# A change to a kernel

A Trainium2 kernel in raw Bass. Each change is traced through the code before it is run; then its result is given, and at the end why.

## The inputs

From the reference program:

~~~python
D_MODEL = 1024
BATCH = 1
SEQ = 256
DEPTH = 1
DEC_BATCH = 1
DEC_SEQ = 512
PAST_LEN = 128
GRID_W = 64
MIX_WIDTH = D_MODEL
NA_HEADS = 8
NA_HEAD_DIM = 64
NA_WIDTH = NA_HEADS * NA_HEAD_DIM
NA_ROWS = 8
NA_COLS = 16
RET_HEADS = 4
RET_HEAD_DIM = 128
RET_WIDTH = RET_HEADS * RET_HEAD_DIM
RET_CHUNK = 128
ROPE_BASE = 10000.0
IN_COLS = 3 * NA_WIDTH + 4 * RET_WIDTH
PEER_HEADS = 8
PEER_QDIM = 256
PEER_HALF = PEER_QDIM // 2
N_KEYS = 128
N_EXPERTS = N_KEYS * N_KEYS
PEER_TOPK = 16
PEER_BLOCK = 128
EPS = 1e-6
kernel_name = 'hymba_na_retnet_peer_encoder'
_drawn_inputs = setup_inputs
def setup_inputs(seed: int = 0) -> dict:
    key = jax.random.key(seed)
    ks = jax.random.split(key, 16)
    f32 = jnp.float32
    base = 1.0 - 2.0 ** (-5.0 - jnp.arange(RET_HEADS, dtype=f32))
    logit = jnp.log(base) - jnp.log1p(-base)
    return {
        'x_prompt': jax.random.normal(ks[0], (BATCH, SEQ, D_MODEL), f32),
        'x_sample': jax.random.normal(ks[1], (DEC_BATCH, DEC_SEQ, D_MODEL), f32),
        'norm1_g': 1.0 + 0.02 * jax.random.normal(ks[2], (DEPTH, D_MODEL), f32),
        'w_in': jax.random.normal(ks[3], (DEPTH, D_MODEL, IN_COLS), f32) * D_MODEL ** -0.5,
        'na_rpb': 0.1 * jax.random.normal(ks[4], (DEPTH, NA_HEADS, 2 * NA_ROWS - 1, 2 * NA_COLS - 1), f32),
        'ret_decay_fwd': logit[None, :] + 0.1 * jax.random.normal(ks[5], (DEPTH, RET_HEADS), f32),
        'ret_decay_bwd': logit[None, :] + 0.1 * jax.random.normal(ks[6], (DEPTH, RET_HEADS), f32),
        'ret_norm_g': 1.0 + 0.02 * jax.random.normal(ks[7], (DEPTH, RET_WIDTH), f32),
        'w_out': jax.random.normal(ks[8], (DEPTH, MIX_WIDTH, D_MODEL), f32) * MIX_WIDTH ** -0.5,
        'norm2_g': 1.0 + 0.02 * jax.random.normal(ks[9], (DEPTH, D_MODEL), f32),
        'peer_w_q': jax.random.normal(ks[10], (DEPTH, D_MODEL, PEER_HEADS * PEER_QDIM), f32) * D_MODEL ** -0.5,
        'peer_sub_keys': jax.random.normal(ks[11], (DEPTH, PEER_HEADS, 2, N_KEYS, PEER_HALF), f32) * PEER_HALF ** -0.5,
        'peer_u': jax.random.normal(ks[12], (DEPTH, N_EXPERTS, D_MODEL), f32) * D_MODEL ** -0.5,
        'peer_v': 0.5 * jax.random.normal(ks[13], (DEPTH, N_EXPERTS, D_MODEL), f32),
        'final_g': 1.0 + 0.02 * jax.random.normal(ks[14], (D_MODEL,), f32),
    }
def setup_inputs(seed=0):
    import zlib
    import numpy as np
    out = dict(_drawn_inputs(seed))
    spreads = {}
    factors = {}
    for name, (base, spread) in spreads.items():
        noise = np.random.default_rng([zlib.crc32(name.encode()), seed]).standard_normal(out[name].shape)
        drawn = base * np.exp(spread * noise) if base else spread * noise
        out[name] = __import__('jax').numpy.asarray(drawn.astype(out[name].dtype))
    for name, factor in factors.items():
        out[name] = (out[name] * factor).astype(out[name].dtype)
    return out
~~~

## The kernel

This version passes the check below. Parts that the changes do not touch are left out, as marked.

~~~python
import math
from contextlib import ExitStack
import concourse.bass as bass
import numpy as np
from concourse import mybir
F32 = mybir.dt.float32
F32R = mybir.dt.float32r
U32 = mybir.dt.uint32
ALU = mybir.AluOpType
ACT = mybir.ActivationFunctionType
AX = mybir.AxisListType
P = 128
D_MODEL = 1024
SEQ, DEC_SEQ = 256, 512
NT = (SEQ + DEC_SEQ) // P
TOK = NT * P
HALF = TOK // 2
TPH = NT // 2
KD = D_MODEL // P
GRID_W = 64
NA_HEADS, NA_DIM, NA_COLS, NA_ROWS = 8, 64, 16, 8
RET_HEADS, RET_DIM = 4, 128
WIDTH = 512
PEER_HEADS, TOPK, N_KEYS = 8, 16, 128
EPS = 1e-6
SEQS = [(0, SEQ // P), (SEQ // P, DEC_SEQ // P)]
C_NA_QK, C_NA_V, C_RET_QK, C_RET_V, C_RET_G, C_OUT, C_WQ, C_END = 0, 8, 12, 20, 24, 28, 36, 52
RING = 4
AHEAD = 3
BAND_ROWS = 14
DIFF = 896
EARLY_ROWS = [6] * NT + [4]
EARLY = sum(EARLY_ROWS)
STORES = 4
# ... lines 35 to 48 left out
def encoder_program(nc, a):
    KB = 1024
    base0 = -(-nc.sbuf_base // 32) * 32
    ctx = ExitStack()
    with ctx:
# ... lines 54 to 59 left out
        ht_hi = sb("ht_hi", 0, [P, KD, TOK], F32R)
        ht_lo = sb("ht_lo", 24 * KB, [P, KD, TOK], F32R)
        at = 48 * KB
        small = {}
        for name, cols in (("ident", 128), ("iota", 128), ("g1", KD), ("g2", KD), ("dec_f", 4), ("dec_b", 4),
                           ("lg", 8), ("lgt", 40), ("ssq", 3 * NT), ("ms", 3 * NT), ("rms", 3 * NT),
                           ("rstd", 3 * NT), ("mx", UNITS), ("nmx", UNITS), ("psum_", UNITS), ("prec", UNITS),
                           ("winmask", GRID_W)):
# ... lines 68 to 72 left out
        mix = sb("mix", A0, [P, NT, D_MODEL])
        x2 = sb("x2", A0, [P, NT, D_MODEL])
# ... lines 75 to 78 left out
        na_qk = sb("na_qk", R0, [P, 8, TOK])
        ret_v = sb("ret_v", R0, [P, NT, WIDTH])
        ret_gate = sb("ret_gate", R0 + 12 * KB, [P, NT, WIDTH])
        ret_qk = sb("ret_qk", R0 + 24 * KB, [P, 8, TOK])
        x_again = sb("x_again", R0 + 24 * KB, [P, NT, D_MODEL])
        W0 = R0 + 48 * KB
        h_tile = sb("h_tile", W0, [P, 2, D_MODEL])
# ... lines 86 to 93 left out
        dmat = sb("dmat", W0 + 16 * KB, [P, 2, DIFF])
# ... lines 95 to 104 left out
        q_t = sb("q_t", R0, [P, 16, TOK])
# ... lines 106 to 137 left out
        act_g = sb("act_g", W0 + 3 * KB, [P, 2, HALF])
        w_f = sb("w_f", W0 + 6 * KB, [P, 2, HALF])
        w_hi = sb("w_hi", W0 + 9 * KB, [P, 2, HALF], F32R)
        w_lo = sb("w_lo", W0 + 12 * KB, [P, 2, HALF], F32R)
        v_lo = sb("v_lo", W0 + 15 * KB, [P, 4, 1024], F32R)
# ... lines 143 to 160 stand in the diff
        gate_in = [S["g_in0"], S["g_in1"]]
        act_in, early_out = [S["act_in0"], S["act_in1"]], [S["early_out0"], S["early_out1"]]
        ITERS, EARLY_ITERS = N_KEYS // 4, EARLY // 4
# ... lines 164 to 171 left out
        def tile_cols(t):
            return slice(t * P, (t + 1) * P)
        def half_cols(m):
            return slice(m * HALF, (m + 1) * HALF)
        def is_token_major(c):
# ... lines 177 to 187 stand in the diff
        for h, q in ret_units:
            att_first.append(att_first[-1] + SEQS[q][1])
        block = ctx.enter_context(nc.Block())
# ... lines 191 to 207 stand in the diff
            def load_u(row, par):
                sp.dma_start(raw[:, par, :], a["experts"][row, 0]).then_inc(u_in[par], 16)
            def load_v(row, par):
                sp.dma_start(raw[:, 2 + par, :], a["experts"][row, 1]).then_inc(v_in[par], 16)
            for par in range(2):
                sp.wait_ge(S["lo_ready"], C_END - RING + par + 1)
                load_u(par, par)
            for t in range(1, NT):
                sp.wait_ge(S["s_evac"], 4 * t + 4)
# ... lines 217 to 222 stand in the diff
            load_scores(1)
            def store_gates(t, first, n, done):
                sp.dma_start(a["gates"][bass.ds(first, n), :, tile_cols(t)].rearrange("i j t -> j i t"),
                             stage[:, bass.ds(first, n)]).then_inc(done, 16)
            PART = N_KEYS // STORES
# ... lines 228 to 244 left out
                    sp.wait_ge(S["tk_first"], 4 * t + 4)
                    load_scores(t + 1)
# ... lines 247 to 252 stand in the diff
                sp.wait_ge(early_out[m], 16 * EARLY)
            def load_gates(i, e, par):
                sp.dma_start(g_in[:, par, :], a["gates"][row_of(i, e), :, half_cols(half_of(e))]
# ... lines 256 to 260 left out
            sp.wait_ge(S["g_first"], 16)
            sp.wait_ge(S["g_out"], 16 * GATE_STORES)
            for e in range(2):
                load_gates(0, e, e)
# ... lines 265 to 273 stand in the diff
                if not (end and e >= 6):
                    sp.wait_ge(S["w_ready"], i * 8 + (e + 1))
# ... lines 276 to 281 left out
                if par == 1 and not (end and not early):
                    sp.wait_ge(S["v_lo"], row + 1)
# ... lines 284 to 298 stand in the diff
            for e in range(8):
                step(EARLY_ITERS - 1, e, early=e < 6)
# ... lines 301 to 305 left out
            for t in range(NT):
                sp.wait_ge(S["y_out"], t + 1)
                sp.dma_start(a["y"][t], x2[:, t, :]).then_inc(S["late_in"], 16)
            sp.wait_ge(S["late_in"], 16 * NT)
        @block.gpsimd
        def _(pool):
            steps = Steps(pool, S["pool_step"])
            steps.add(pool.memset(s["ident"][:, :], 0.0))
            pool.iota(s["iota"][:, :], [[1, P]], base=0, channel_multiplier=0,
                      allow_small_or_imprecise_dtypes=True).then_inc(S["pool_const"], 1)
            steps.settle()
            pool.affine_select(out=s["ident"][:, :], in_=s["ident"][:, :], compare_op=ALU.not_equal, fill=1.0,
                               base=0, pattern=[[-1, P]], channel_multiplier=1).then_inc(S["pool_const"], 1)
            for dst, src in ((s["g1"], a["g1"]), (s["g2"], a["g2"]), (s["winmask"], a["winmask"])):
                pool.dma_start(dst[:, :], src).then_inc(S["const_in"], 16)
            pool.dma_start(s["dec_f"][:, :], a["dec_f"].partition_broadcast(P)).then_inc(S["const_in"], 16)
            pool.dma_start(s["dec_b"][:, :], a["dec_b"].partition_broadcast(P)).then_inc(S["const_in"], 16)
            pool.wait_ge(S["const_in"], 80)
# ... lines 324 to 333 left out
            for dst, src in ((cos, a["cos"]), (sin, a["sin"]), (diff, a["diff"]), (perm, a["perm"])):
                pool.dma_start(dst[:, :], src).then_inc(S["mid_in"], 16)
            pool.dma_start(ngain[:, :], a["ret_norm"].partition_broadcast(P)).then_inc(S["mid_in"], 16)
            pool.wait_ge(S["mid_in"], 80)
            pool.wait_ge(S["t_evac"], 32)
            for r in range(16):
                if r >= 2:
                    pool.wait_ge(S["rot_done"], r - 1)
                pool.tensor_tensor(rot_cos[:, r % 2], ret_qk[:, r // 2, half_cols(r % 2)],
                                   cos[:, half_cols(r % 2)], ALU.mult).then_inc(S["rot_c"], 1)
            for t in range(NT):
                pool.wait_ge(S["gate_silu"], t + 1)
                pool.tensor_tensor(ret_gate[:, t], ret_gate[:, t], ngain[:, :], ALU.mult
                                   ).then_inc(S["gate_ready"], 1)
            pool.wait_ge(S["src_ready"], 3 * NT)
            pool.wait_ge(S["tr_done"], 3 * NT)
            pool.dma_start(keys_t[:, :, :], a["keys"]).then_inc(S["keys_in"], 16)
            def decode(t):
                pool.wait_ge(S["tk_pos"], t + 1)
                keys = tif[:, t % 2].rearrange("p (h two) k -> p h two k", two=2)
                for k, one in enumerate((one1, one2)):
                    o4 = one[:, :, :].rearrange("p (h k) j -> p h k j", h=PEER_HEADS)
                    pool.tensor_tensor(o4, o4, keys[:, :, k, None, :].broadcast_to([P, PEER_HEADS, TOPK, TOPK]),
                                       ALU.mult).then_inc(S["one_ready"], 1)
            def hold(ready, n):
                pool.wait_ge(ready, n)
# ... lines 360 to 366 left out
            def lo(which, row, par, slot):
                hold(S[which + "_hi"], row + 1)
                hi_part, lo_part = split[which]
                pool.tensor_tensor(lo_part[:, slot], raw[:, par if which == "u" else 2 + par],
                                   hi_part[:, slot].bitcast(F32), ALU.subtract).then_inc(S[which + "_lo"], 1)
            def gated(t):
                with pool.Fori(0, P // (4 * HOT)) as i:
                    for k in range(HOT):
                        hold(S["hot_ready"], i * HOT + (32 * t + k + 1))
                        pool.tensor_tensor(hot_a[:, k], hot_a[:, k],
                                           idx_t[:, 2, t % 2, bass.ds(i * (4 * HOT) + 4 * k, 4), None
                                                 ].broadcast_to([P, 4, P]), ALU.mult).then_inc(S["hot_gated"], 1)
# ... lines 379 to 398 left out
            pool.wait_ge(S["g_first"], 16 * STORES)
# ... lines 400 to 410 left out
        def _(act):
            def hi(c):
                act.wait_ge(raw_in[c % RING], 16 * (c // RING + 1))
# ... lines 414 to 462 stand in the diff
                act.wait_ge(S["v_done"], t + 1)
                act.activation(mix[:, t, WIDTH:], ps[:, 2 + t, :], ACT.Copy).then_inc(S["v_evac"], 1)
            for n in range(UNITS + 2):
                if n < UNITS:
                    L = SEQS[seq_of(n % NT)][1] * P
# ... lines 468 to 487 left out
            for g in range(2):
                for c in range(C_RET_V + 4 * g, C_RET_G + 4 * g):
                    if c + AHEAD < C_OUT:
                        hi(c + AHEAD)
                for t in range(NT):
                    act.wait_ge(S["v_done"], NT * (g + 1) + t + 1)
                    if g == 0:
# ... lines 495 to 504 stand in the diff
                               ps[:, 6 + r % 2, 0:n * P].rearrange("p (t e) -> p t e", t=n),
# ... lines 506 to 523 stand in the diff
            def early_row(i, par, first, last):
                for m in range(2):
# ... lines 526 to 548 left out
            def hi(which, par, n, slot):
                act.wait_ge((u_in if which == "u" else v_in)[par], n)
                act.activation(split[which][0][:, slot], raw[:, par if which == "u" else 2 + par], ACT.Copy
                               ).then_inc(S[which + "_hi"], 1)
            row = 0
            for t, rows in enumerate(EARLY_ROWS):
# ... lines 555 to 566 left out
                else:
                    act.wait_ge(S["tk_diff"], t + 1)
                    act.activation(gexp[:, t % 2], gexp[:, t % 2], ACT.Exp).then_inc(S["tk_exp"], 1)
                if t >= 2:
                    act.wait_ge(S["g_out"], 16 * (STORES * (t - 1) if t < NT else GATE_STORES))
# ... lines 572 to 575 left out
            def step(i, e, early, end=False):
# ... lines 577 to 585 left out
                act.activation(w_hi[:, par], w_f[:, par], ACT.Copy).then_inc(S["w_hi_ready"], 1)
# ... lines 587 to 594 left out
            act.wait_ge(S["g_first"], 16 * STORES)
# ... lines 596 to 600 left out
            with act.Fori(EARLY_ITERS, ITERS - 1) as i:
                for e in range(8):
# ... lines 603 to 609 stand in the diff
                for k, (l, r) in enumerate(((lhs[0], rhs[0]), (lhs[0], rhs[1]), (lhs[1], rhs[0]))):
# ... lines 611 to 629 stand in the diff
                    if n >= 2:
                        pe.wait_ge(S["t_evac"], n - 1)
                for e in range(8 * part, 8 * part + 8):
# ... lines 633 to 639 stand in the diff
                g, cc, sl = v_group(c), c % 4, c % RING
                pe.wait_ge(S["lo_ready"], c + 1)
                for t in range(NT):
                    for kk in range(2):
                        k, cols = 2 * cc + kk, slice(kk * 512, kk * 512 + 512)
                        last = exact(ps[:, 2 + t, :], (ht_hi[:, k, tile_cols(t)], ht_lo[:, k, tile_cols(t)]),
                                     (sp_hi[:, sl, cols], sp_lo[:, sl, cols]), k == 0, k == KD - 1)
                    if cc == 3:
                        last.then_inc(S["v_done"], 1)
# ... lines 649 to 657 stand in the diff
            for c in range(C_NA_V, C_RET_QK):
                v_chunk(c)
            pe.wait_ge(S["t_evac"], 2 * C_NA_V)
            pe.wait_ge(S["v_evac"], NT)
            for n in range(UNITS + 2):
                if n < UNITS:
                    h, t = n // NT, n % NT
                    t0, nt = SEQS[seq_of(t)]
                    part = slice(64 * (h % 2), 64 * (h % 2) + 64)
# ... lines 667 to 671 left out
                if 1 <= n <= UNITS:
                    u = n - 1
                    nt = SEQS[seq_of(u % NT)][1]
# ... lines 675 to 681 left out
                if n >= 2:
                    u = n - 2
                    h, t = u // NT, u % NT
                    t0, nt = SEQS[seq_of(t)]
# ... lines 686 to 688 left out
                    for k in range(nt):
                        last = pe.matmul(ps[:, 6 + u % 2, 0:NA_DIM], na_pt[:, u % 2, tile_cols(k)],
                                         mix[:, t0 + k, WIDTH + h * NA_DIM:WIDTH + (h + 1) * NA_DIM],
                                         start=k == 0, stop=k == nt - 1)
                    last.then_inc(S["na_summed"], 1)
# ... lines 694 to 706 stand in the diff
                    pe.matmul(ps[:, r % 2, 0:HALF], perm[:, :], ret_qk[:, r // 2, half_cols(r % 2)],
# ... lines 708 to 722 stand in the diff
                    pe.wait_ge(S["ret_copied"], r - 1)
                for t in range(nt):
                    for k in range(nt):
                        last = pe.matmul(ps[:, 6 + r % 2, tile_cols(t)], att[:, r % 2, k, tile_cols(t)],
# ... lines 727 to 741 stand in the diff
            def turn_choice(t):
                pe.wait_ge(S["tk_chosen"], t + 1)
# ... lines 744 to 746 left out
                    last = pe.transpose(ps[:, 6, tile_cols(k)], chosen[:, k, :], s["ident"][:, :])
# ... lines 748 to 783 left out
            pe.wait_ge(S["t_evac"], 64)
# ... lines 785 to 813 left out
            def add_experts(i, e):
# ... lines 815 to 817 left out
                for t in range(TPH):
                    w = (w_hi[:, par, tile_cols(t)], w_lo[:, par, tile_cols(t)])
                    if par == 0 and positive(i * 12 + (3 * (e // 2) - 2 + t)):
                        pe.wait_ge(S["y_added"], i * 12 + (3 * (e // 2) - 2 + t))
                    for c in range(2):
                        cols = slice(c * 512, c * 512 + 512)
# ... lines 824 to 842 left out
        def _(dve):
            steps = Steps(dve, S["dve_step"])
            def lo(c):
# ... lines 846 to 857 stand in the diff
                src, col = (mix, t) if n == 0 else (x2, NT + t)
                tt = n * NT + t
                if t >= 2:
                    dve.wait_ge(S["tr_done"], tt - 1)
                dve.tensor_scalar(h_tile[:, t % 2], src[:, t, :], s["rstd"][:, col:col + 1], None, ALU.mult
                                  ).then_inc(S["src_ready"], 1)
            def turned_lo(n, t, gain):
                tt = n * NT + t
                dve.wait_ge(S["hi_evac"], tt + 1)
                bank = 2 + 2 * (tt % 2)
                for k in range(KD):
# ... lines 869 to 879 stand in the diff
                dve.wait_ge(S["const_in"], 80)
                for k, src in enumerate((s["dec_f"], s["dec_b"])):
                    steps.add(dve.tensor_copy(d[:, 4 * k:4 * k + 4], src[:, :]))
                steps.settle()
                dve.tensor_scalar(y, d, -1.0, None, ALU.mult).then_inc(S["dve_step"], 1)
# ... lines 885 to 904 left out
                steps.add(dve.tensor_tensor(acc, acc, z, ALU.mult))
                steps.add(dve.tensor_scalar(y, d, 0.0, None, ALU.min))
                steps.settle()
# ... lines 908 to 921 stand in the diff
                lo(c + AHEAD)
            for c in range(C_NA_V, C_RET_QK):
                lo(c + AHEAD)
            for n in range(UNITS + 2):
# ... lines 926 to 944 left out
                if n >= 2:
# ... lines 946 to 951 left out
                    dve.tensor_scalar(mix[:, t, h * NA_DIM:(h + 1) * NA_DIM], ps[:, 6 + u % 2, 0:NA_DIM],
                                      s["prec"][:, u:u + 1], None, ALU.mult).then_inc(S["na_out"], 1)
                if n < UNITS and n % 6 == 1:
                    lo(C_RET_QK + n // 6 + AHEAD)
            dve.wait_ge(S["mid_in"], 80)
            for c in range(C_RET_V, C_OUT):
                if c + AHEAD < C_OUT:
                    lo(c + AHEAD)
                for r in (2 * (c - C_RET_V), 2 * (c - C_RET_V) + 1):
                    dve.wait_ge(S["rot_mm"], r + 1)
                    dve.tensor_tensor(rot_sin[:, r % 2], ps[:, r % 2, 0:HALF], sin[:, half_cols(r % 2)],
                                      ALU.mult).then_inc(S["rot_s"], 1)
# ... lines 964 to 967 left out
            def decay_argument(h):
                steps.add(dve.tensor_scalar(back[:, :], diff[:, :], 0.0, s["lg"][:, 4 + h:5 + h], ALU.min, ALU.mult))
                steps.add(dve.tensor_scalar(dmat[:, h % 2], diff[:, :], 0.0, s["lg"][:, h:h + 1], ALU.max, ALU.mult))
                steps.settle()
                dve.tensor_tensor(dmat[:, h % 2], dmat[:, h % 2], back[:, :], ALU.add
# ... lines 973 to 985 stand in the diff
                for k in range(nt):
                    dve.wait_ge(S["ret_qk_done"], att_first[r] + k + 1)
                    off = 384 - k * P
# ... lines 989 to 994 stand in the diff
                last.then_inc(S["ret_stat"], 1)
            dve.wait_ge(S["ret_stat"], len(ret_units))
            for k in range(NT * RET_HEADS):
# ... lines 998 to 1000 left out
            dve.tensor_scalar(ret_rs[:, :], mv[:, :, 1], EPS, None, ALU.add).then_inc(S["ret_var"], 1)
            dve.wait_ge(S["ret_sd"], 1)
            steps.add(dve.reciprocal(ret_rs[:, :], ret_std[:, :]))
            steps.settle()
            dve.wait_ge(S["ret_copied"], len(ret_units))
            dve.wait_ge(S["gate_ready"], NT)
            for t in range(NT):
                for h in range(RET_HEADS):
                    o = mix[:, t, WIDTH + h * P:WIDTH + (h + 1) * P]
                    k = t * RET_HEADS + h
                    last = dve.tensor_scalar(o, o, mv[:, k, 0:1], ret_rs[:, k:k + 1], ALU.subtract, ALU.mult)
                steps.add(last)
# ... lines 1013 to 1034 stand in the diff
            for c in range(C_WQ, C_END - AHEAD):
                lo(c + AHEAD)
            def best_keys(t):
# ... lines 1038 to 1133 left out
            dve.wait_ge(S["lo_ready"], C_END)
# ... lines 1135 to 1156 left out
            def add_sums(i, e):
                if isinstance(i, int) and i == 0:
                    dve.wait_ge(x2_in[half_of(e + 7)], 16)
                for t in range(TPH):
# ... lines 1161 to 1164 left out
                    last.then_inc(S["y_added"], 1)
            def step(i, e, early):
# ... lines 1167 to 1174 left out
                dve.tensor_tensor(w_f[:, par], act_g[:, par], g_in[:, par], ALU.mult).then_inc(S["w_ready"], 1)
# ... lines 1176 to 1185 left out
            with dve.Fori(EARLY_ITERS, ITERS - 1) as i:
                for e in range(8):
                    step(i, e, False)
# ... lines 1189 to 1197 stand in the diff
def shape_constants():
    f = np.float32
# ... lines 1200 to 1225 left out
    cut = [w[:, 512 * k:512 * k + 512] for k in range(7)]
# ... lines 1227 to 1243 left out
def kernel(**inputs):
# ... lines 1245 to 1248 left out
    for name, v in laid_out(**{k: np.asarray(x) for k, x in inputs.items()}).items():
        arrays[f"in_{name}"] = v
        aps[name] = nc.dram_tensor(f"in_{name}", v.shape, mybir.dt.from_np(v.dtype), kind="ExternalInput").ap()
    aps["gates"] = nc.dram_tensor("gates", (N_KEYS, N_KEYS, TOK), F32, kind="Internal").ap()
    aps["early"] = nc.dram_tensor("early", (EARLY, 2, P, HALF), F32, kind="Internal").ap()
    aps["scores"] = nc.dram_tensor("scores", (NT, P, 16, N_KEYS), F32, kind="Internal").ap()
    aps["x2_park"] = nc.dram_tensor("x2_park", (P, NT, D_MODEL), F32, kind="Internal").ap()
    aps["y"] = nc.dram_tensor("out_y", (NT, P, D_MODEL), F32, kind="ExternalOutput").ap()
# ... lines 1257 to 1260 left out
~~~

## The check

Each version is built for the chip and then run in the instruction-level simulator with its race detector on. The run must end, and the outputs must be finite and agree with the reference within bounds. A version can fail by a data race, a semaphore race, a deadlock, NaN or inf, wrong values, a read of memory that it has not written, or a refusal by the build. The simulator fills memory that was never written with NaN and refuses most reads of bytes that still belong to an earlier tile.

## Change 1, to the kernel above

~~~diff
--- before.py
+++ after.py
@@ -143,18 +143,19 @@
         split = {"u": (u_hi, u_lo), "v": (v_hi, v_lo)}
         ps = ctx.enter_context(nc.psum_tensor("ps", [P, 8, 512], F32))
         S = {n: sem(n) for n in (
-            "pool_const", "const_in", "x_in", "mid_in", "late_in", "raw_in0", "raw_in1", "raw_in2", "raw_in3",
+            "pool_const", "const_in", "x_in0", "x_in1", "mid_in", "late_in", "raw_in0", "raw_in1", "raw_in2", "raw_in3",
             "hi_ready", "lo_ready", "v_used", "ss_done", "ms_ready", "rms_ready", "src_ready", "tr_done",
             "hi_evac", "lo_evac", "t_done", "t_evac", "v_done", "v_evac", "band_in0", "band_in1", "band_ready",
             "na_scored", "na_max", "na_exp", "na_turned", "na_copied", "na_summed", "na_out",
             "rot_mm", "rot_c", "rot_s", "rot_done", "decay_arg", "decay_ready", "ret_qk_done", "ret_att",
-            "ret_o", "ret_stat", "ret_copied", "ret_var", "ret_sd", "gate_silu", "gate_ready", "xa_in",
+            "ret_o", "na_tr", "na_hi", "na_lo", "ret_stat", "ret_copied", "ret_var", "ret_sd", "gate_silu", "gate_ready", "xa_in",
             "dve_step", "pool_step", "sc_done", "tk_first", "tk_second", "tk_diff", "tk_exp", "tk_pos",
             "one_ready", "tk_chosen", "idx_turned", "idx_ready", "x2_out", "hot_ready", "hot_gated",
             "gate_mm", "gate_evac", "g_out", "g_first", "x2_in0", "x2_in1", "s_evac", "park0", "park1", "s_in", "keys_in", "fg_in", "lg_arg", "pool_pass", "lg_exp",
             "u_in0", "u_in1", "v_in0", "v_in1", "g_in0", "g_in1", "act_in0", "act_in1", "early_out0", "early_out1", "u_hi", "u_lo", "v_hi", "v_lo",
             "a_done", "gelu_done", "w_ready", "w_hi_ready", "w_lo_ready", "y_done", "y_added", "y_out")}
         raw_in = [S[f"raw_in{i}"] for i in range(RING)]
+        x_in = [S["x_in0"], S["x_in1"]]
         band_in = [S["band_in0"], S["band_in1"]]
         park, x2_in = [S["park0"], S["park1"]], [S["x2_in0"], S["x2_in1"]]
         u_in, v_in = [S["u_in0"], S["u_in1"]], [S["v_in0"], S["v_in1"]]
@@ -177,11 +178,16 @@
             return C_NA_V <= c < C_RET_QK or C_RET_V <= c < C_WQ
         def t_index(c):
             return c if c < C_NA_V else c - 4 if c < C_RET_V else c - 20
+        def t_number(c, m):
+            k = t_index(c)
+            return 2 * k + m if k not in (0, 1, 16, 17) else 2 * (k - k % 2) + 2 * m + k % 2
+        def first_order(c):
+            return [(c, 0), (c + 1, 0), (c, 1), (c + 1, 1)]
         def v_group(c):
             return {C_NA_V: 0, C_RET_V: 1, C_RET_G: 2, C_OUT: 3, C_OUT + 4: 4}[c - c % 4]
         def used(c):
             if not is_token_major(c):
-                return S["t_done"], 2 * t_index(c) + 2
+                return S["t_done"], t_number(c, 1) + 1
             return (S["v_done"], NT * v_group(c) + NT) if c % 4 == 3 else (S["v_used"], 3 * v_group(c) + c % 4 + 1)
         ret_units = [(h, q) for h in range(RET_HEADS) for q in range(2)]
         att_first = [0]
@@ -191,17 +197,17 @@
         @block.sync
         def _(sp):
             for t in range(NT):
-                sp.dma_start(mix[:, t, :], a["x"][t]).then_inc(S["x_in"], 16)
+                sp.dma_start(mix[:, t, :], a["x"][t]).then_inc(x_in[t // TPH], 16)
             def load_chunk(c):
                 if c >= RING:
                     sp.wait_ge(S["lo_ready"], c - RING + 1)
                 sp.dma_start(raw[:, c % RING, :], a["front"][c]).then_inc(raw_in[c % RING], 16)
-            for c in range(C_OUT):
+            for c in range(C_OUT + RING):
                 load_chunk(c)
             sp.wait_ge(S["ret_o"], len(ret_units))
             for t in range(NT):
                 sp.dma_start(x_again[:, t, :], a["x"][t]).then_inc(S["xa_in"], 16)
-            for c in range(C_OUT, C_END):
+            for c in range(C_OUT + RING, C_END):
                 load_chunk(c)
             sp.wait_ge(S["src_ready"], 3 * NT)
             sp.dma_start(a["x2_park"], x2[:, :, :]).then_inc(S["x2_out"], 16)
@@ -217,6 +223,9 @@
                 sp.dma_start(a["scores"][t], sc_out[:, (t - 1) % 2]).then_inc(park[(t - 1) % 2], 16)
             for k in range(2):
                 sp.wait_ge(park[k], 16 * ((NT - k) // 2))
+            def load_x2(m):
+                tiles = slice(m * TPH, m * TPH + TPH)
+                sp.dma_start(x2[:, tiles, :], a["x2_park"][:, tiles, :]).then_inc(x2_in[m], 16)
             def load_scores(t):
                 sp.dma_start(s_cur[:, :, :], a["scores"][t]).then_inc(S["s_in"], 16)
             sp.wait_ge(S["sc_done"], 4 * NT)
@@ -247,6 +256,8 @@
             sp.wait_ge(S["tk_second"], NT)
             for par in range(2):
                 load_v(par, par)
+            sp.wait_ge(S["tk_chosen"], NT)
+            load_x2(0)
             sp.wait_ge(S["gate_evac"], 32 * NT)
             store_gates(NT - 1, 0, PART, S["g_first"])
             for m in range(2):
@@ -265,9 +276,7 @@
             for par in range(2):
                 sp.wait_ge(S["v_lo"], par + 1)
                 load_v(2 + par, par)
-            for m in range(2):
-                tiles = slice(m * TPH, m * TPH + TPH)
-                sp.dma_start(x2[:, tiles, :], a["x2_park"][:, tiles, :]).then_inc(x2_in[m], 16)
+            load_x2(1)
             def step(i, e, early, end=False):
                 r, par = e % 4 // 2, e % 2
                 row = i * 4 + (2 * (e // 4) + 2 + r)
@@ -284,15 +293,15 @@
                     load_v(row + 2, r)
             for e in range(8):
                 step(0, e, True)
-                if e in (1, 4, 7):
-                    store_gates(NT - 1, (e // 3 + 1) * PART, PART, S["g_first"])
-            sp.wait_ge(S["g_first"], 16 * STORES)
+                if e in (1, 3, 5):
+                    store_gates(NT - 1, (e + 1) // 2 * PART, PART, S["g_first"])
             with sp.Fori(1, 3) as i:
                 for e in range(8):
                     step(i, e, True)
             for par in range(2):
                 sp.wait_ge(S["u_lo"], EARLY + par + 1)
                 load_u(EARLY + 2 + par, par)
+            sp.wait_ge(S["g_first"], 16 * STORES)
             with sp.Fori(3, EARLY_ITERS - 1) as i:
                 for e in range(8):
                     step(i, e, True)
@@ -414,49 +423,48 @@
                 if c >= RING:
                     act.wait_ge(*used(c - RING))
                 act.activation(sp_hi[:, c % RING], raw[:, c % RING], ACT.Copy).then_inc(S["hi_ready"], 1)
-            def squares(n, ready):
+            def squares(n, m, ready):
                 src, scratch = (mix, junk) if n == 0 else (x2, junk) if n == 1 else (x2, junk2)
-                for t in range(NT):
+                for t in range(m * TPH, m * TPH + TPH):
                     act.wait_ge(*ready(t))
                     if n + t:
                         act.wait_ge(S["ss_done"], NT * n + t)
                     act.activation(scratch[:, :], src[:, t, :], ACT.Square,
                                    accum_out=s["ssq"][:, NT * n + t:NT * n + t + 1]).then_inc(S["ss_done"], 1)
-                act.wait_ge(S["ms_ready"], n + 1)
-                act.activation(s["rms"][:, NT * n:NT * n + NT], s["ms"][:, NT * n:NT * n + NT],
-                               ACT.Sqrt).then_inc(S["rms_ready"], 1)
-            def turned_hi(n, gain):
-                for t in range(NT):
-                    tt = n * NT + t
-                    act.wait_ge(S["tr_done"], tt + 1)
-                    if n == 1:
-                        act.wait_ge(*used(C_OUT - 1))
-                    if n == 2:
-                        act.wait_ge(*used(C_WQ - 1))
-                    bank = 2 + 2 * (tt % 2)
-                    for k in range(KD):
-                        src = ps[:, bank + k // 4, (k % 4) * P:(k % 4 + 1) * P]
-                        dst = ht_hi[:, k, tile_cols(t)]
-                        if gain is None:
-                            last = act.activation(dst, src, ACT.Copy)
-                        else:
-                            last = act.activation(dst, src, ACT.Copy, scale=gain[:, k:k + 1])
-                    last.then_inc(S["hi_evac"], 1)
+                act.wait_ge(S["ms_ready"], 2 * n + m + 1)
+                cols = slice(NT * n + m * TPH, NT * n + m * TPH + TPH)
+                act.activation(s["rms"][:, cols], s["ms"][:, cols], ACT.Sqrt).then_inc(S["rms_ready"], 1)
+            def turned_hi(n, t, gain):
+                tt = n * NT + t
+                act.wait_ge(S["tr_done"], tt + 1)
+                if n == 2:
+                    act.wait_ge(*used(C_WQ - 1))
+                for k in range(KD):
+                    src = ps[:, 2 + 2 * (tt % 2) + k // 4, tile_cols(k % 4)]
+                    last = act.activation(ht_hi[:, k, tile_cols(t)], src, ACT.Copy, scale=gain[:, k:k + 1])
+                last.then_inc(S["hi_evac"], 1)
+            def heads_hi(t, k0, ready, n, done):
+                act.wait_ge(ready, n)
+                last = act.activation(ht_hi[:, k0:k0 + 4, tile_cols(t)],
+                                      ps[:, t % 2, :].rearrange("p (k n) -> p k n", k=4), ACT.Copy)
+                last.then_inc(done, 1)
             def t_out(c, m, dst):
-                n = 2 * t_index(c) + m
+                n = t_number(c, m)
                 act.wait_ge(S["t_done"], n + 1)
-                act.activation(dst[:, half_cols(m)], ps[:, m, 0:HALF], ACT.Copy).then_inc(S["t_evac"], 1)
-            for c in range(AHEAD):
-                hi(c)
-            squares(0, lambda t: (S["x_in"], 16 * NT))
+                act.activation(dst[:, half_cols(m)], ps[:, n % 2, 0:HALF], ACT.Copy).then_inc(S["t_evac"], 1)
+            for m in range(2):
+                squares(0, m, lambda t: (x_in[t // TPH], 16 * TPH))
             act.wait_ge(S["const_in"], 80)
-            turned_hi(0, s["g1"])
+            for t in range(NT):
+                turned_hi(0, t, s["g1"])
+                if t < AHEAD:
+                    hi(t)
             act.wait_ge(S["lg_arg"], 1)
             act.activation(s["lgt"][:, 8:16], s["lgt"][:, 16:24], ACT.Exp).then_inc(S["lg_exp"], 1)
-            for c in range(C_NA_V):
-                hi(c + AHEAD)
-                for m in range(2):
-                    t_out(c, m, na_qk[:, c, :])
+            for c, m in first_order(C_NA_QK) + [(c, m) for c in range(2, C_NA_V) for m in range(2)]:
+                if (c, m) in ((0, 0), (1, 1)) or m == 0 and c >= 2:
+                    hi(c + AHEAD)
+                t_out(c, m, na_qk[:, c, :])
             for c in range(C_NA_V, C_RET_QK):
                 hi(c + AHEAD)
             for t in range(NT):
@@ -495,10 +503,17 @@
                         act.activation(ret_v[:, t], ps[:, 2 + t, :], ACT.Copy).then_inc(S["v_evac"], 1)
                     else:
                         act.activation(ret_gate[:, t], ps[:, 2 + t, :], ACT.Silu).then_inc(S["gate_silu"], 1)
+            for c in range(C_OUT, C_OUT + AHEAD):
+                hi(c)
+            def decay(h):
+                act.wait_ge(S["decay_arg"], h + 1)
+                act.activation(dmat[:, h % 2], dmat[:, h % 2], ACT.Exp).then_inc(S["decay_ready"], 1)
+            decay(0)
             for r, (h, q) in enumerate(ret_units):
-                if q == 0:
-                    act.wait_ge(S["decay_arg"], h + 1)
-                    act.activation(dmat[:, h % 2], dmat[:, h % 2], ACT.Exp).then_inc(S["decay_ready"], 1)
+                if q == 0 and h + 1 < RET_HEADS:
+                    decay(h + 1)
+                if r < NT:
+                    heads_hi(r, 0, S["na_tr"], r + 1, S["na_hi"])
                 t0, n = SEQS[q]
                 act.wait_ge(S["ret_stat"], r + 1)
                 act.activation(mix[:, t0:t0 + n, WIDTH + h * P:WIDTH + (h + 1) * P],
@@ -506,18 +521,19 @@
                                ACT.Copy).then_inc(S["ret_copied"], 1)
             act.wait_ge(S["ret_var"], 1)
             act.activation(ret_std[:, :], ret_rs[:, :], ACT.Sqrt).then_inc(S["ret_sd"], 1)
-            for c in range(C_OUT, C_OUT + AHEAD):
-                hi(c)
-            turned_hi(1, None)
-            for c in range(C_OUT, C_WQ):
+            hi(C_OUT + AHEAD)
+            for t in range(NT):
+                heads_hi(t, 4, S["tr_done"], NT + t + 1, S["hi_evac"])
+            for c in range(C_OUT + 1, C_WQ):
                 hi(c + AHEAD)
-            squares(1, lambda t: (S["v_evac"], 2 * NT + NT + t + 1))
-            turned_hi(2, s["g2"])
-            for c in range(C_WQ, C_END):
-                if c + AHEAD < C_END:
+            for m in range(2):
+                squares(1, m, lambda t: (S["v_evac"], 2 * NT + NT + t + 1))
+            for t in range(NT):
+                turned_hi(2, t, s["g2"])
+            for c, m in first_order(C_WQ) + [(c, m) for c in range(C_WQ + 2, C_END) for m in range(2)]:
+                if ((c, m) in ((C_WQ, 0), (C_WQ + 1, 1)) or m == 0 and c >= C_WQ + 2) and c + AHEAD < C_END:
                     hi(c + AHEAD)
-                for m in range(2):
-                    t_out(c, m, q_t[:, c - C_WQ, :])
+                t_out(c, m, q_t[:, c - C_WQ, :])
             def early_hi(row, par, n):
                 act.wait_ge(u_in[par], n)
                 act.activation(sp_hi[:, par], raw[:, par], ACT.Copy).then_inc(S["u_hi"], 1)
@@ -603,7 +619,8 @@
                     step(i, e, False)
             for e in range(8):
                 step(ITERS - 1, e, False, end=True)
-            squares(2, lambda t: (S["y_added"], 3 * (2 * N_KEYS // 2 - 2) + t + 1))
+            for m in range(2):
+                squares(2, m, lambda t: (S["y_added"], 3 * (2 * N_KEYS // 2 - 2) + t + 1))
         @block.tensor
         def _(pe):
             def exact(out, lhs, rhs, start, stop):
@@ -611,19 +628,31 @@
                     last = pe.matmul(out, l, r, start=start and k == 0, stop=stop and k == 2,
                                      skip_group_check=True)
                 return last
-            def turn(n, src):
-                for t in range(NT):
-                    tt = n * NT + t
-                    pe.wait_ge(S["src_ready"], tt + 1)
-                    if tt >= 2:
-                        pe.wait_ge(S["lo_evac"], tt - 1)
-                    bank = 2 + 2 * (tt % 2)
-                    for k in range(KD):
-                        last = pe.transpose(ps[:, bank + k // 4, (k % 4) * P:(k % 4 + 1) * P],
-                                            src(t)[:, k * P:(k + 1) * P], s["ident"][:, :])
-                    last.then_inc(S["tr_done"], 1)
+            def turn(n, t):
+                tt = n * NT + t
+                pe.wait_ge(S["src_ready"], tt + 1)
+                if t >= 2:
+                    pe.wait_ge(S["lo_evac"], tt - 1)
+                bank = 2 + 2 * (tt % 2)
+                for k in range(KD):
+                    last = pe.transpose(ps[:, bank + k // 4, tile_cols(k % 4)], h_tile[:, t % 2, tile_cols(k)],
+                                        s["ident"][:, :])
+                last.then_inc(S["tr_done"], 1)
+            def first_chunks(n, c):
+                for t in range(NT - 1):
+                    turn(n, t)
+                t_part(c, 0, 0)
+                t_part(c, 0, 1)
+                turn(n, NT - 1)
+                t_part(c, 0, 2)
+                for part in range(3):
+                    t_part(c + 1, 0, part)
+                pe.wait_ge(S["lo_evac"], NT * n + NT)
+                for cc in (c, c + 1):
+                    for part in range(3):
+                        t_part(cc, 1, part)
             def t_part(c, m, part):
-                n = 2 * t_index(c) + m
+                n = t_number(c, m)
                 sl = c % RING
                 if part == 0:
                     pe.wait_ge(S["lo_ready"], c + 1)
@@ -633,7 +662,7 @@
                     k, which = e // 3, e % 3
                     w = (sp_hi, sp_hi, sp_lo)[which][:, sl, k * P:(k + 1) * P]
                     x = (ht_hi, ht_lo, ht_hi)[which][:, k, half_cols(m)]
-                    last = pe.matmul(ps[:, m, 0:HALF], w, x, start=e == 0, stop=e == 23, skip_group_check=True)
+                    last = pe.matmul(ps[:, n % 2, 0:HALF], w, x, start=e == 0, stop=e == 23, skip_group_check=True)
                 if part == 2:
                     last.then_inc(S["t_done"], 1)
             def v_chunk(c):
@@ -649,9 +678,8 @@
                 if cc < 3:
                     last.then_inc(S["v_used"], 1)
             pe.wait_ge(S["pool_const"], 2)
-            turn(0, lambda t: h_tile[:, t % 2])
-            pe.wait_ge(S["lo_evac"], NT)
-            for c in range(C_NA_V):
+            first_chunks(0, C_NA_QK)
+            for c in range(C_NA_QK + 2, C_NA_V):
                 for m in range(2):
                     for part in range(3):
                         t_part(c, m, part)
@@ -694,13 +722,13 @@
                 if n < UNITS:
                     t_part(C_RET_QK + n // 6, n % 6 // 3, n % 3)
             pe.wait_ge(S["na_out"], UNITS)
-            pe.wait_ge(S["mid_in"], 80)
             for c in range(C_RET_V, C_OUT):
                 if c == C_RET_G:
                     pe.wait_ge(S["v_evac"], 2 * NT)
                 v_chunk(c)
                 for r in (2 * (c - C_RET_V), 2 * (c - C_RET_V) + 1):
                     if r == 0:
+                        pe.wait_ge(S["mid_in"], 80)
                         pe.wait_ge(S["t_evac"], 32)
                     if r >= 2:
                         pe.wait_ge(S["rot_s"], r - 1)
@@ -708,15 +736,28 @@
                               start=True, stop=True).then_inc(S["rot_mm"], 1)
             pe.wait_ge(S["rot_done"], 16)
             pe.wait_ge(S["gate_silu"], NT)
-            for r, (h, q) in enumerate(ret_units):
+            def ret_scores(r):
+                h, q = ret_units[r]
                 t0, nt = SEQS[q]
-                cols = slice(t0 * P, (t0 + nt) * P)
                 for k in range(nt):
                     n = att_first[r] + k
                     if n >= 4:
                         pe.wait_ge(S["ret_att"], n - 3)
                     pe.matmul(ps[:, 2 + n % 4, 0:nt * P], ret_qk[:, 4 + h, tile_cols(t0 + k)],
-                              ret_qk[:, h, cols], start=True, stop=True).then_inc(S["ret_qk_done"], 1)
+                              ret_qk[:, h, t0 * P:(t0 + nt) * P], start=True, stop=True
+                              ).then_inc(S["ret_qk_done"], 1)
+            ret_scores(0)
+            for r, (h, q) in enumerate(ret_units):
+                if r + 1 < len(ret_units):
+                    ret_scores(r + 1)
+                if r < NT:
+                    if r >= 2:
+                        pe.wait_ge(S["na_lo"], r - 1)
+                    for k in range(4):
+                        last = pe.transpose(ps[:, r % 2, tile_cols(k)], mix[:, r, tile_cols(k)],
+                                            s["ident"][:, :])
+                    last.then_inc(S["na_tr"], 1)
+                t0, nt = SEQS[q]
                 pe.wait_ge(S["ret_att"], att_first[r + 1])
                 if r >= 2:
                     pe.wait_ge(S["ret_stat"], r - 1)
@@ -727,15 +768,26 @@
                                          ret_v[:, t0 + k, h * P:(h + 1) * P], start=k == 0, stop=k == nt - 1,
                                          skip_group_check=True)
                 last.then_inc(S["ret_o"], 1)
-            turn(1, lambda t: mix[:, t, :])
+            pe.wait_ge(S["na_lo"], NT)
+            pe.wait_ge(S["ret_stat"], len(ret_units))
+            pe.wait_ge(S["ret_copied"], len(ret_units))
+            v_chunk(C_OUT)
+            v_chunk(C_OUT + 1)
+            for t in range(NT):
+                pe.wait_ge(S["src_ready"], NT + t + 1)
+                if t >= 2:
+                    pe.wait_ge(S["lo_evac"], NT + t - 1)
+                for k in range(4):
+                    last = pe.transpose(ps[:, t % 2, tile_cols(k)], mix[:, t, (4 + k) * P:(5 + k) * P],
+                                        s["ident"][:, :])
+                last.then_inc(S["tr_done"], 1)
             pe.wait_ge(S["lo_evac"], 2 * NT)
-            for c in range(C_OUT, C_WQ):
+            for c in range(C_OUT + 2, C_WQ):
                 if c == C_OUT + 4:
                     pe.wait_ge(S["v_evac"], 3 * NT)
                 v_chunk(c)
-            turn(2, lambda t: h_tile[:, t % 2])
-            pe.wait_ge(S["lo_evac"], 3 * NT)
-            for c in range(C_WQ, C_END):
+            first_chunks(2, C_WQ)
+            for c in range(C_WQ + 2, C_END):
                 for m in range(2):
                     for part in range(3):
                         t_part(c, m, part)
@@ -846,12 +898,12 @@
                 dve.wait_ge(S["hi_ready"], c + 1)
                 dve.tensor_tensor(sp_lo[:, c % RING], raw[:, c % RING], sp_hi[:, c % RING].bitcast(F32),
                                   ALU.subtract).then_inc(S["lo_ready"], 1)
-            def rstd(n):
-                cols = slice(NT * n, NT * n + NT)
-                dve.wait_ge(S["ss_done"], NT * (n + 1))
+            def rstd(n, m):
+                cols = slice(NT * n + m * TPH, NT * n + m * TPH + TPH)
+                dve.wait_ge(S["ss_done"], NT * n + m * TPH + TPH)
                 dve.tensor_scalar(s["ms"][:, cols], s["ssq"][:, cols], 1.0 / D_MODEL, EPS, ALU.mult, ALU.add
                                   ).then_inc(S["ms_ready"], 1)
-                dve.wait_ge(S["rms_ready"], n + 1)
+                dve.wait_ge(S["rms_ready"], 2 * n + m + 1)
                 steps.add(dve.reciprocal(s["rstd"][:, cols], s["rms"][:, cols]))
                 steps.settle()
             def normed(n, t):
@@ -869,11 +921,13 @@
                     src = ps[:, bank + k // 4, (k % 4) * P:(k % 4 + 1) * P]
                     hi_part = ht_hi[:, k, tile_cols(t)].bitcast(F32)
                     dst = ht_lo[:, k, tile_cols(t)]
-                    if gain is None:
-                        last = dve.tensor_tensor(dst, src, hi_part, ALU.subtract)
-                    else:
-                        last = dve.scalar_tensor_tensor(dst, src, gain[:, k:k + 1], hi_part, ALU.mult, ALU.subtract)
+                    last = dve.scalar_tensor_tensor(dst, src, gain[:, k:k + 1], hi_part, ALU.mult, ALU.subtract)
                 last.then_inc(S["lo_evac"], 1)
+            def heads_lo(t, k0, ready, n, done):
+                dve.wait_ge(ready, n)
+                dve.tensor_tensor(ht_lo[:, k0:k0 + 4, tile_cols(t)],
+                                  ps[:, t % 2, :].rearrange("p (k n) -> p k n", k=4),
+                                  ht_hi[:, k0:k0 + 4, tile_cols(t)].bitcast(F32), ALU.subtract).then_inc(done, 1)
             def log_decays():
                 lg, w = s["lg"], s["lgt"]
                 d, y, z, z2, acc = (w[:, 8 * k:8 * k + 8] for k in range(5))
@@ -908,14 +962,17 @@
                 steps.add(dve.tensor_tensor(lg[:, :], y, acc, ALU.subtract))
                 steps.settle()
                 steps.add(dve.tensor_scalar(lg[:, 4:8], lg[:, 4:8], -1.0, None, ALU.mult))
-            for c in range(AHEAD):
-                lo(c)
-            rstd(0)
             dve.wait_ge(S["const_in"], 80)
             for t in range(NT):
+                if t == 0:
+                    rstd(0, 0)
                 normed(0, t)
+                if t == 1:
+                    rstd(0, 1)
                 if t:
                     turned_lo(0, t - 1, s["g1"])
+                if 1 <= t <= AHEAD:
+                    lo(t - 1)
             turned_lo(0, NT - 1, s["g1"])
             log_decays()
             for c in range(C_NA_V):
@@ -973,13 +1030,13 @@
                                   ).then_inc(S["decay_arg"], 1)
             dve.wait_ge(S["rot_done"], 16)
             dve.wait_ge(S["na_exp"], UNITS)
+            for c in range(C_OUT, C_OUT + AHEAD):
+                lo(c)
             decay_argument(0)
-            for r, (h, q) in enumerate(ret_units):
-                t0, nt = SEQS[q]
+            def decayed(r):
+                h, q = ret_units[r]
+                nt = SEQS[q][1]
                 L = nt * P
-                if q == 0 and h + 1 < RET_HEADS:
-                    dve.wait_ge(S["decay_arg"], h + 1)
-                    decay_argument(h + 1)
                 if r >= 2:
                     dve.wait_ge(S["ret_o"], r - 1)
                 dve.wait_ge(S["decay_ready"], h + 1)
@@ -989,6 +1046,16 @@
                     dve.scalar_tensor_tensor(att[:, r % 2, k, 0:L], ps[:, 2 + (att_first[r] + k) % 4, 0:L],
                                              RET_DIM ** -0.5, dmat[:, h % 2, off:off + L], ALU.mult, ALU.mult
                                              ).then_inc(S["ret_att"], 1)
+            decayed(0)
+            for r, (h, q) in enumerate(ret_units):
+                t0, nt = SEQS[q]
+                if q == 0 and h + 1 < RET_HEADS:
+                    dve.wait_ge(S["decay_arg"], h + 1)
+                    decay_argument(h + 1)
+                if r + 1 < len(ret_units):
+                    decayed(r + 1)
+                if r < NT:
+                    heads_lo(r, 0, S["na_hi"], r + 1, S["na_lo"])
                 dve.wait_ge(S["ret_o"], r + 1)
                 for t in range(nt):
                     last = dve.bn_stats(stats[:, (t0 + t) * RET_HEADS + h, :], ps[:, 6 + r % 2, tile_cols(t)])
@@ -1013,22 +1080,24 @@
                 steps.settle()
                 dve.tensor_tensor(mix[:, t, WIDTH:], mix[:, t, WIDTH:], ret_gate[:, t], ALU.mult
                                   ).then_inc(S["src_ready"], 1)
-            for c in range(C_OUT, C_OUT + AHEAD):
-                lo(c)
-            for t in range(NT):
-                turned_lo(1, t, None)
+            lo(C_OUT + AHEAD)
+            for t in range(NT):
+                heads_lo(t, 4, S["hi_evac"], NT + t + 1, S["lo_evac"])
             dve.wait_ge(S["xa_in"], 16 * NT)
             for half in range(2):
-                for c in range(C_OUT + 4 * half, C_OUT + 4 * half + 4):
+                for c in range(C_OUT + 4 * half + (half == 0), C_OUT + 4 * half + 4):
                     lo(c + AHEAD)
                 cols = slice(half * 512, half * 512 + 512)
                 for t in range(NT):
                     dve.wait_ge(S["v_done"], NT * (3 + half) + t + 1)
                     dve.tensor_tensor(x2[:, t, cols], ps[:, 2 + t, :], x_again[:, t, cols], ALU.add
                                       ).then_inc(S["v_evac"], 1)
-            rstd(1)
-            for t in range(NT):
+            for t in range(NT):
+                if t == 0:
+                    rstd(1, 0)
                 normed(1, t)
+                if t == 1:
+                    rstd(1, 1)
                 if t:
                     turned_lo(2, t - 1, s["g2"])
             turned_lo(2, NT - 1, s["g2"])
@@ -1189,9 +1258,10 @@
             for e in range(8):
                 step(ITERS - 1, e, False)
             add_sums(ITERS - 1, 8)
-            rstd(2)
             dve.wait_ge(S["fg_in"], 16)
             for t in range(NT):
+                if t % TPH == 0:
+                    rstd(2, t // TPH)
                 col = 2 * NT + t
                 dve.scalar_tensor_tensor(x2[:, t, :], x2[:, t, :], s["rstd"][:, col:col + 1], fgain[:, :],
                                          ALU.mult, ALU.mult).then_inc(S["y_out"], 1)
~~~

### Trace

1. Hunks in order.
- Semaphores: `x_in` becomes `x_in0/x_in1`; `na_tr`, `na_hi`, `na_lo` are new.
- `t_number`, `first_order`, and `used` through `t_number`.
- SP: x loads on two semaphores; chunks 28..31 loaded before the `ret_o` wait.
- SP: `load_x2(0)` after `tk_chosen`, `load_x2(1)` at the old place; last-tile gate stores at e = 1, 3, 5; the `g_first` wait moves after `Fori(1, 3)`.
- ACT: `squares` in halves, `turned_hi` per tile, `heads_hi`, `decay` one head ahead, and new places for `hi`.
- PE: `first_chunks`, t parts in bank `n % 2`, score matmuls one unit ahead, transposes of `mix` in banks 0/1, `v_chunk(28)` and `v_chunk(29)` early.
- DVE: `rstd(n, m)`, `heads_lo`, `decayed`, and moved `lo` calls.

2. Numbering. For k = 0, 1, `2 * (k - k % 2) + 2 * m + k % 2` gives (0,0)=0, (1,0)=1, (0,1)=2, (1,1)=3. For k = 16, 17 it gives 32, 33, 34, 35. The others keep 2k+m. PE's order in `first_chunks` and ACT's in `first_order` both follow 0, 1, 2, 3, so `t_done` and `t_evac` count in number order. Bank `n % 2` is guarded by `t_evac >= n-1`, which is the evacuation of n-2. `used(0)` is `t_done >= 3` and `used(1)` is `t_done >= 4`; both name the last reader of the slot.

3. Does the early `t_part(c, 0, ...)` read half 0 of `ht` before it is complete? PE runs turn(0..4) first. `turn(n, 4)` waits for `lo_evac >= 6n+3`: 3 for n=0 and 15 for n=2. Three tiles are 384 columns, exactly HALF. Half 1 is read after `lo_evac >= NT * n + NT`. Turns use banks 2..5 and the parts use banks 0/1, so they do not meet.

4. Startup deadlock. DVE does rstd(0,0), normed 0, normed 1, rstd(0,1), turned_lo 0, lo(0), and so on. ACT does both `squares` before any `turned_hi`, and rstd(0,1) needs only `ss_done >= 6` and `rms_ready >= 2`. ACT then runs turned_hi(0), hi(0), turned_hi(1), hi(1). DVE at t=2 waits for `tr_done >= 1`, then does turned_lo(1) and lo(1), which need only ACT's first two pairs. At t=3 comes lo(2). PE's part (0,0) needs `lo_ready >= 1`, and (1,0) needs 2. ACT then waits on `lg_arg`, which DVE raises in `log_decays` after turned_lo(5); turn(5) precedes part 2 of (0,0) and waits for `src_ready >= 6` and `lo_evac >= 4`, both reachable. hi(3) and hi(4) go with (0,0) and (1,1); hi(4) needs `t_done >= 3`, already met by then. No cycle.

5. `turn` now tests `t >= 2` rather than `tt >= 2`. For n=2, t=0 or 1, banks 2..5 were last read by the x2 additions. `src_ready >= 13` comes from normed(1,0), after all twelve additions on the DVE queue. The Trainium skill states that VectorE's queue is strict FIFO and that engine-attached increments fire on completion. A same-engine read-after-write needs more: `normed` reads `x2` and `rstd`, and the chain v_evac, ss_done, ms_ready, rms_ready plus `steps.settle()` covers them per half.

6. New overlap: DVE writes `h_tile` tiles 0, 1 while ACT still runs squares for half 1 into `junk`. Do these share bytes? `h_tile` is W0..W0+8 KB; `junk` is declared in lines left out. Printed lines do not settle it. `x2`/`mix` reads by both engines are harmless. At the end DVE rewrites x2 tiles 0..2 after `ss_done >= 15`, while ACT reads tiles 3..5; disjoint.

7. Retention, by hand. `att_first` is 0, 2, 6, 8, 12, ... PE issues scores n=0,1 for unit 0, then n=2..5; n=4 waits for `ret_att >= 1` and n=5 for 2, both from `decayed(0)`. DVE does decayed(0), decay_argument(1), decayed(1) (`ret_att` reaches 6), then heads_lo(0). ACT does decay(0), decay(1) at `decay_arg >= 2`, heads_hi(0), then waits for `ret_stat`. PE reaches `na_tr`=1 after scores 2..5, so heads_lo(0) is released, then `ret_o`=1 releases the statistics.
At r=1 DVE's decayed(2) waits for `ret_o >= 1` and `decay_ready >= 2`. At r=2 decayed(3) waits for `ret_o >= 2`, made by PE's r=1, which needs only `ret_att >= 6`. At r=7 nothing follows. Slot `att[:, r % 2]` is freed by `ret_o >= r-1`.

8. Is `dmat[0]` overwritten too soon by decay_argument(2)? It runs at r=2; decayed(0) and decayed(1) were issued in earlier trips, and DVE's wait for `ret_o >= 2` at the end of r=1 covers their reads, since PE's matmuls for that unit follow its wait for `ret_att >= 6`; `decay_ready` orders ACT's use. Closed.

9. Banks 0/1 for the heads. Rotations there end with `rot_done >= 16`. Transposes of tile r wait for `na_lo >= r-1`; ACT reads, then DVE through `na_hi`. `ht_hi[:, 0:4]` is overwritten only after `na_tr`, which follows the gate projections in PE order; the Trainium skill says MATMULs complete in program order. The operands are 4x128 views of one 2 KiB bank, one PSUM input on DVE, F32R output in SBUF. `mix[:, r, 0:512]` was finished at `na_out`; ACT meanwhile writes columns 512 up.

10. Early output chunks. `v_chunk(28)` and `v_chunk(29)` use k=0..3, the attention half, covered by `na_lo >= 6`. They accumulate in banks 2..7; `ret_att`, `ret_stat` and `ret_copied` free those. The second half's transposes go to banks 0/1, so their start flags cannot clear the open sums in banks 2..7: the skill says the zero region is the output's own bank. `lo_evac >= 12` precedes `v_chunk(30)`.

11. Chunk bookkeeping. ACT hi: 28..30, 31, then c=29..35 gives 32..38. DVE lo: 28..30, 31, 32..34, 35..38. They agree. SP loads 28..31 on `lo_ready >= 25..28`, all raised before retention, so hi(28) is not stuck behind `ret_o`. hi(32) waits for `v_used >= 10` from v_chunk(28); chunk 32 waits for `lo_ready >= 29`. hi(35) waits for `v_done >= 24`, needing lo(31), already done. At the query stage lo(36), lo(37) precede `normed`, so the early parts find `lo_ready >= 38`. Moving the `mid_in` wait is harmless: it still precedes the first `perm` matmul.

12. Gates. `store_gates` at e=1,3,5 stores rows 32, 64, 96. Trips i=1, 2 with their prefetch touch gate rows near 4..13, inside the first 32 rows, covered by `g_first >= 16`. The full wait stands before `Fori(3, ...)`. ACT and Pool wait for all four stores, already issued in trip 0, so no hang.

13. `load_x2(0)` writes A0..A0+12 KB once `tk_chosen >= 6`. Is something alive there, such as `chosen`, still read by `turn_choice`, or `hot_a`? Those addresses are left out. The split by half, with half 1 kept at its old place, fits a layout where the first 12 KB is free by then, but that is not shown. Its reader waits on `x2_in[...]`.

14. Semaphore use: four more names, about 110 in all, under the 256 on the core, of which some are reserved. All printed uses of `x_in`, `ms_ready` (2n+m+1) and `rms_ready` are converted.

15. Nothing printed fails. The riskiest accesses are `load_x2(0)` over unseen scratch and `junk` beside `h_tile`; a fault there would be a race. Among the printed accesses the riskiest is the early half-0 product, closed by `pe.wait_ge(S["lo_evac"], tt - 1)` in turn 4. The forecast is a pass.

Verdict before the run: it passes the check (chance of passing: 77 in 100).

### Result

The version passed the check.

## Why change 1 passed

A near version deadlocked:

~~~text
DeadlockException: Deadlock detected!
simulate(): machine quiescent with 18 timeline(s) still parked — deadlock:
  core 0 I-10498: parked on SemWait { wait: SyncWait { sync_type: semaphore, id: 118, ant_name: Some("hi_evac"), wait_mode: sem_ge_imm, wait_value: Some(1), wait_reg: None }, receive_overhead_ns: 7 }
  core 0 I-1376: parked on SemWait { wait: SyncWait { sync_type: semaphore, id: 128, ant_name: Some("na_max"), wait_mode: sem_ge_imm, wait_value: Some(6), wait_reg: None }, receive_overhead_ns: 8 }
[cut]
~~~

From that version to this one:

~~~diff
--- before.py
+++ after.py
@@ -965,7 +965,9 @@
             dve.wait_ge(S["const_in"], 80)
             for t in range(NT):
-                if t % TPH == 0:
-                    rstd(0, t // TPH)
+                if t == 0:
+                    rstd(0, 0)
                 normed(0, t)
+                if t == 1:
+                    rstd(0, 1)
                 if t:
                     turned_lo(0, t - 1, s["g1"])
@@ -1092,7 +1094,9 @@
                                       ).then_inc(S["v_evac"], 1)
             for t in range(NT):
-                if t % TPH == 0:
-                    rstd(1, t // TPH)
+                if t == 0:
+                    rstd(1, 0)
                 normed(1, t)
+                if t == 1:
+                    rstd(1, 1)
                 if t:
                     turned_lo(2, t - 1, s["g2"])
~~~

The easiest place to break is the startup order between DVE and ACT. ACT runs `for m in range(2): squares(0, m, ...)` in full before its first `turned_hi`. `squares(0, 1, ...)` stops at `act.wait_ge(S["ms_ready"], 2)`, and only DVE's `rstd(0, 1)` makes that second increment. DVE's `turned_lo(0, 0, ...)`, in trip t = 1, waits for `hi_evac >= 1`, which only ACT's first `turned_hi` makes.

In this version `if t == 1: rstd(0, 1)` stands before that `turned_lo`. `rstd(0, 1)` needs only `ss_done >= 6` and `rms_ready >= 2`, which ACT gives without DVE's turned tiles.

In the near version `if t % TPH == 0` put `rstd(0, 1)` at t = 3. DVE waited at t = 1 for `hi_evac >= 1` while ACT waited for `ms_ready >= 2`. The message's wait on `hi_evac` with value 1 fits exactly; its instruction I-10498 is likely DVE's. The `na_max` wait is likely a downstream one.

The second norm had the same cycle, `ms_ready >= 4` against `hi_evac >= 13`, behind the first and not run. The last norm has no `turned_lo`, so `rstd(2, t // TPH)` is safe. The deciding rule, in-order queues with no cycle among waits, comes from the code and the skill's strict FIFO for ScalarE and VectorE.

On a chip. No chip run of this version is shown, and a pass in the simulator leaves that open.

The trace in hindsight. The forecast was right. Step 4 decided it: it gave the order `rstd(0,1)`, then `turned_lo 0`, and that ACT does both `squares` first. It did not repeat this for the second norm, and step 15 ranked other accesses as riskier.

Step 8 is false in "issued in earlier trips": `decayed(0)` stands before the loop. Step 12 is false in "all four stores, already issued in trip 0": one is issued before it, three in it. Step 14's "about 110" recounts to 105 names.

Steps 6 and 13 rested on left-out layouts, and step 12's gate rows on a left-out `row_of`. The pass settles these doubts for the simulator only.

To carry over. When a reduction shared by two engines is split into halves, check that each half's handshake is issued before the first wait on work that the other engine does only after all the halves.
